# A change to a kernel

A Trainium2 kernel in raw Bass. Each change is traced through the code before it is run; then its result is given, and at the end why.

## The inputs

From the reference program:

~~~python
D_MODEL = 1024
BATCH = 1
SEQ = 256
DEPTH = 2
N_EVEN = (DEPTH + 1) // 2
N_ODD = DEPTH // 2
POOL_WINDOWS = (2, 4, 8, 16)
POOL_GROUPS = 4
POOL_WIDTH = D_MODEL // 2
POOL_GDIM = POOL_WIDTH // POOL_GROUPS
SGU_GROUPS = 4
SGU_WIDTH = D_MODEL // 2
SGU_GDIM = SGU_WIDTH // SGU_GROUPS
SGU_CHUNK = 128
EVEN_IN = POOL_WIDTH + 2 * SGU_WIDTH
EVEN_MIX = POOL_WIDTH + SGU_WIDTH
NSA_HEADS = 8
NSA_KV_GROUPS = 2
NSA_HPG = NSA_HEADS // NSA_KV_GROUPS
NSA_HEAD_DIM = 64
NSA_WIDTH = NSA_HEADS * NSA_HEAD_DIM
NSA_KV_WIDTH = NSA_KV_GROUPS * NSA_HEAD_DIM
CMP_BLOCK = 32
CMP_STRIDE = 16
CMP_HIDDEN = 128
SEL_BLOCK = 64
SEL_TOPK = 16
WINDOW = 512
Q_BLOCK = 128
FORCE_SCORE = 1.0e4
ROPE_THETA = 500000.0
ROPE_DIM = NSA_HEAD_DIM // 4
RET_HEADS = 4
RET_HEAD_DIM = 128
RET_WIDTH = RET_HEADS * RET_HEAD_DIM
RET_CHUNK = 128
RET_THETA = 10000.0
ODD_IN = NSA_WIDTH + 6 * NSA_KV_WIDTH + 3 * NSA_HEADS + 4 * RET_WIDTH
ODD_MIX = NSA_WIDTH + RET_WIDTH
NEG_INF = -1.0e30
N_MOD = 9
def setup_inputs(seed=0):
    out = dict(first_inputs(seed))
    for name, value in second_inputs(seed + 1).items():
        if name != "x":
            out[name + "_2"] = value
    return out
def setup_inputs(seed=0):
    import zlib
    import numpy as np
    out = dict(_drawn_inputs(seed))
    spreads = {}
    factors = {'ev_sgu_ln_g': 2.706,
     'ev_sgu_ln_b': 6.956,
     'od_cmp_k_pos': 8.0,
     'norm_g_2': 4.208,
     'da_subln_2': 8.0,
     'ga_q_norm_2': 8.0,
     'ga_k_norm_2': 8.0}
    for name, (base, spread) in spreads.items():
        noise = np.random.default_rng([zlib.crc32(name.encode()), seed]).standard_normal(out[name].shape)
        drawn = base * np.exp(spread * noise) if base else spread * noise
        out[name] = __import__('jax').numpy.asarray(drawn.astype(out[name].dtype))
    for name, factor in factors.items():
        out[name] = (out[name] * factor).astype(out[name].dtype)
    return out
~~~

## The kernel

This version passes the check below. Parts that the changes do not touch are left out, as marked.

~~~python
from collections import namedtuple
from contextlib import ExitStack
import numpy as np
import concourse.bass as bass
from concourse import mybir
P = 128
D = 1024
KD = D // P
T = 256
T2 = 2 * T
F = 2816
KF = F // P
# ... lines 13 to 32 left out
    for seg, (blocks, size, tiles) in enumerate(SEGMENTS):
# ... lines 34 to 61 left out
VEC_COLS = {}
# ... lines 63 to 68 left out
    VEC_COLS[_name] = (_at, _n)
# ... lines 70 to 81 left out
Mark = namedtuple("Mark", "sem n")
def build(nc, A, out):
    fp32, f32r, i32 = mybir.dt.float32, mybir.dt.float32r, mybir.dt.int32
    ACT, ALU, AX = mybir.ActivationFunctionType, mybir.AluOpType, mybir.AxisListType.X
    MUL, ADD, SUB = ALU.mult, ALU.add, ALU.subtract
    ds = bass.ds
    with ExitStack() as ctx:
        def sb(name, shape, dt=fp32):
            return ctx.enter_context(nc.sbuf_tensor(name, shape, dt))
        H = sb("H", [P, KD, T2])
        HN = [sb("HN_hi", [P, KD, T2], f32r), sb("HN_lo", [P, KD, T2], f32r)]
        Y = sb("Y", [P, KD, T2])
        WHI = [sb(f"whi{s}", [P, BLK], f32r) for s in range(2)]
        with ExitStack() as g:
            RAW = [g.enter_context(nc.sbuf_tensor(f"raw{s}", [P, BLK], fp32)) for s in range(SLOTS)]
        WLO = [sb(f"wlo{s}", [P, BLK], f32r) for s in range(SLOTS)]
        TMP = [sb(f"tmp{s}", [P, T2]) for s in range(2)]
        HALVES = [sb("half0", [P, 2 * T2]), sb("half1", [P, 2 * T2])]
        SQ = [HALVES[1][:, s * T2:(s + 1) * T2] for s in range(2)]
        ACC = sb("acc", [P, T2])
# ... lines 102 to 108 stand in the diff
                 g.enter_context(nc.sbuf_tensor("G_lo", [P, KF, T2], f32r))]
        ARENA = sb("ARENA", [P, 2 * KF * T2])
        BANK = [ctx.enter_context(nc.psum_tensor(f"bank{n}", [P, 512], fp32)) for n in range(8)]
# ... lines 112 to 118 stand in the diff
        block = ctx.enter_context(nc.Block())
        def vec(name, a=0, n=None):
            at, size = VEC_COLS[name]
            return VEC[:, at + a:at + (size if n is None else a + n)]
        ident, ones = vec("ident"), vec("ones")
        def carve():
            at = [0]
# ... lines 126 to 140 left out
        def program(pe=None, act=None, dve=None, pool=None, sp=None):
            count = dict.fromkeys(names, 0)
            NV, NS, NT, NG = nc.vector, nc.scalar, nc.tensor, nc.gpsimd
            def up(name, n=1):
                count[name] += n
                return Mark(sems[name], count[name])
            def now(name):
                return Mark(sems[name], count[name])
# ... lines 149 to 184 left out
                        holds[slot] = ("tile_done", DONE[base + b])
# ... lines 186 to 214 left out
                                sp.wait_ge(sems["tile_done"], lin(DONE, base + b + j - SLOTS, i))
# ... lines 216 to 222 left out
                            holds[(base + b - SLOTS + j) % SLOTS] = ("tile_done", DONE[base + b - SLOTS + j])
# ... lines 224 to 237 left out
                        .then_inc(sems["w_lo"], 1)
            def product(out, n, col, wk, x, k, kx, N, w, xp, start, stop):
                return NT.matmul(out[:, 0:N], (WHI[n % 2], WLO[n % SLOTS])[w][:, k * wk + col:k * wk + col + P],
                                 x[xp][:, kx, 0:N], start=start, stop=stop)
            def three(bank, N, n, x, col, kt, wk, x0=0, start=True, stop=True):
                steps = [(a, b, k) for a, b in ((0, 0), (0, 1), (1, 0)) for k in range(kt)]
# ... lines 244 to 315 stand in the diff
                dve.wait_ge(sems[f"half_in{h % 2}"], i * 16 * 2 * gemv + 16 * (base + gemv * t + h // 2 + 1))
                if h % 2 == 0:
                    need = base + gemv * t + h // 2 - 1
                    if need > 0:
                        dve.wait_ge(sems["ada_red"], i * 2 * gemv + need)
                for k in range(4):
                    for s in range(2):
                        at = 16 * (base + gemv * t) + 8 * h + 2 * k + s
# ... lines 324 to 331 left out
            def gemv_reduce(i, t, gemv, base):
                for a in range(gemv):
                    b = gemv * t + a
                    pe.wait_ge(sems["ada_sum"], i * 32 * gemv + 16 * (base + b + 1))
                    for m in range(2):
                        for s in range(2):
                            mm = NT.matmul(BANK[7][:, ds(i * 8 * gemv + (4 * b + 2 * m + s), 1)],
                                           (ACC, DIAG)[b % 2][:, s * T + m * P:s * T + (m + 1) * P], ones[:, 0:1],
# ... lines 340 to 375 stand in the diff
                    if (GU // 2 - 1) * gemv < planned:
                        gemv_reduce(0, GU // 2 - 1, gemv, base)
# ... lines 378 to 380 left out
                            act.wait_ge(sems["tile_done"], i * 8 + (DONE[n] - 1 + m))
# ... lines 382 to 384 left out
                        act.wait_ge(sems["tile_done"], lin(DONE, n + 1, i))
# ... lines 386 to 401 left out
                            dve.wait_ge(sems["tile_done"], i * 8 + (DONE[n + 1] - 1 + m))
# ... lines 403 to 415 left out
                if planned:
                    blocks = planned
                    up("ada_sum", 16 * blocks)
                    reduced, kept, halves_done = up("ada_red", blocks), up("ada_out"), now("ada_sum")
                    first = 2 * GEMV_AT[seg]
                    if on(dve, reduced):
                        NV.tensor_tensor(MOD[:, first:first + 2 * blocks, :], BANK[7][:, 0:4 * blocks].rearrange("p (a s) -> p a s", s=2),
                                         vec("ada_b")[:, first:first + 2 * blocks].unsqueeze(2).to_broadcast([P, 2 * blocks, 2]), ADD)\
                            .then_inc(kept.sem, 1)
                    for L, j, which in GAINS_AFTER[seg]:
# ... lines 426 to 432 stand in the diff
                    pe.wait_ge(hidden.sem, hidden.n - 2)
                    def body(i, n):
                        m = (n - n1) // 2
                        if m >= 2 or not isinstance(i, int):
                            pe.wait_ge(sems["evac"], i * 2 + (e1 + m - 1))
                        for s in range(2):
                            pe.wait_ge(sems["w_lo"], lin(range(1, NBLK + 1), n + s, i))
                            if m == 0 and s == 1:
# ... lines 441 to 465 stand in the diff
                    return False
                for m in marks:
                    if m is not None:
                        eng.wait_ge(*m)
                return True
            def bcast(ap, *shape):
                return ap.to_broadcast([P, *shape])
            filling = {}
            def fill_begin(seg, bank, *free):
                filling.update(blocks=FILLS[seg], at=0, bank=BANK[bank], free=free)
            def fill(products):
                for _ in range(products):
                    block, tile, k = filling["at"] // 16, filling["at"] // 8, filling["at"] % 8
                    if block >= len(filling["blocks"]):
                        return
                    if pe:
                        slot, loads = ADA_AT[filling["blocks"][block]]
                        if filling["at"] == 0:
                            for m in (*filling["free"], silu_c):
                                if m is not None:
                                    pe.wait_ge(*m)
                        if filling["at"] % 16 == 0:
                            pe.wait_ge(sems[f"w_in{slot}"], 16 * loads)
                        col = k * 2 * P + (tile % 2) * P
                        mm = NT.matmul(filling["bank"][:, 2 * tile:2 * tile + 2], RAW[slot][:, col:col + P], C[:, k, :],
                                       start=k == 0, stop=k == KD - 1)
                        if filling["at"] % 16 == 15:
                            mm.then_inc(sems["ada_used"], 1)
                    filling["at"] += 1
            def fill_end():
                fill(16 * len(filling["blocks"]))
                n = len(filling["blocks"])
                if not n:
                    return None
                done = up("ada_used", n)
                tiles = slice(2 * filling["blocks"][0], 2 * filling["blocks"][0] + 2 * n)
                kept = up("ada_out")
                if on(dve, done):
# ... lines 504 to 606 stand in the diff
                hi = up("hn_hi")
                if on(act, *ready):
                    NS.activation(HN[0][:, k, cols], src, ACT.Copy).then_inc(hi.sem, 1)
                lo = up("hn_lo")
# ... lines 611 to 613 left out
            def rope(tiles, rot, cos, sin, *ready, banks=(4, 5, 6, 7)):
                free = [None] * len(banks)
# ... lines 616 to 632 left out
            def tile_norm(items, gain, factor, ready, eps=vec("eps6"), banks=(5, 6)):
# ... lines 634 to 709 left out
                act.dma_start(VEC[:, :], A["vec"]).then_inc(in_vec.sem, 16)
# ... lines 711 to 716 left out
            C = SMALL[:, 48:64].rearrange("p (k s) -> p k s", s=2)
            if on(act, in_vec):
                NS.activation(SMALL[:, 48:64], vec("c"), ACT.Silu).then_inc(silu_c.sem, 1)
            for n in range(2):
                if act:
# ... lines 722 to 734 stand in the diff
            W1, W2 = piece(T), piece(T)
# ... lines 736 to 742 stand in the diff
                act.dma_start(SGUW, A["sgu_w"]).then_inc(in_tab.sem, 16)
# ... lines 744 to 749 stand in the diff
                NG.affine_select(out=SGUW, in_=SGUW, compare_op=ALU.is_ge, fill=0.0, base=0,
                                 pattern=[[0, 4], [1, P]], channel_multiplier=-1).then_inc(sguw.sem, 1)
            act_uv = up("act_step")
            if on(act, z):
                NS.activation(Z[:, 4:12, :], Z[:, 4:12, :], ACT.Gelu_apprx_tanh).then_inc(act_uv.sem, 1)
            last = z
# ... lines 756 to 821 left out
            for g in range(4):
                mm_done = up("pe_step")
                if on(pe, vt, sguw, mixed):
                    for c in range(2):
                        mm = NT.matmul(BANK[g][:, c * P:(c + 1) * P], VT[:, 2 * g + c, :], SGUW[:, g, :], start=True, stop=True)
                    mm.then_inc(mm_done.sem, 1)
                b1, b2 = up("dve_step"), up("dve_step")
                if on(dve, mm_done):
                    NV.tensor_tensor(DIFF[:, g, :].rearrange("p (c t) -> p c t", c=2), BANK[g][:, 0:T].rearrange("p (c t) -> p c t", c=2),
                                     SGUB[:, g, :].unsqueeze(1).to_broadcast([P, 2, P]), ADD).then_inc(b1.sem, 1)
                    dve.wait_ge(*b1)
# ... lines 833 to 842 stand in the diff
            piece = carve()
            Z = piece(28, T)
# ... lines 845 to 849 left out
            PB = [PBS[:, 2 * b:2 * b + 2] for b in range(3)]
            BLKS = PBS.rearrange("p a q -> p (a q)")[:, 0:32 * 30].rearrange("p (l n) -> p l n", l=32)
            COSN, SINN, COSR, SINR = (piece(T) for _ in range(4))
            HID = piece(4, 15)
            KCT, VC = piece(15), piece(P)
            VTOK = piece(4, P)
            GT = piece(2, 24)
            PC = [piece(15) for _ in range(3)]
            PT = [piece(5, P) for _ in range(2)]
# ... lines 859 to 1085 left out
            for hh in range(2):
# ... lines 1087 to 1091 left out
                if on(dve, tot):
                    NV.scalar_tensor_tensor(o2, BANK[4 + hh][:, :], -1.0 / P, o2, MUL, ADD).then_inc(cen.sem, 1)
            nrm = tile_norm([(RO[:, h, :], T, None) for h in range(4)], lambda h: vec("gn_g", h, 1), None, [cen], vec("eps5"), (5, 6))
            for h in range(4):
                gated = up("dve_step")
# ... lines 1097 to 1107 stand in the diff
                exps, mult, trans, copied, pv, kept = {}, {}, {}, {}, {}, {}
                last = len(unit_list)
                def small(at, u, n=2):
                    return SMALL[:, at + 2 * (u % 3):at + 2 * (u % 3) + n]
                NEGM, MAXM, SUM, CO = 0, 6, 24, 30
                for it in range(last + 3):
# ... lines 1114 to 1171 left out
                    if r >= 0:
# ... lines 1173 to 1175 left out
                        if on(pe, copied[r], kept.get(r - 1)):
                            for c in range(nk // P):
                                mm = NT.matmul(BANK[6][:, 0:P], V(k0 // P + c, v), PT[b][:, c * P:(c + 1) * P],
                                               start=c == 0, stop=c == nk // P - 1)
                            mm.then_inc(o.sem, 1)
                        if on(act, o):
# ... lines 1182 to 1188 stand in the diff
            PB = [piece(2, T2) for _ in range(3)]
            PT = [piece(T2) for _ in range(2)]
            CS = piece(2, T)
# ... lines 1192 to 1228 left out
            if on(dve, le):
                NV.tensor_tensor(LP[:, 4:5], LP[:, 3:4], LP[:, 2:3], SUB).then_inc(l4.sem, 1)
                dve.wait_ge(*l4)
                NV.tensor_scalar(LP[:, 5:6], LP[:, 4:5], -LAMBDA_INIT, None, ADD).then_inc(l5.sem, 1)
            both = (slice(0, 64), slice(64, P))
# ... lines 1234 to 1246 stand in the diff
            PB = [piece(2, T2) for _ in range(3)]
            PT = [piece(T2) for _ in range(2)]
            CS = piece(2, T)
# ... lines 1250 to 1253 left out
            first = here()
# ... lines 1255 to 1264 left out
            units = [(Z[:, 4 + h, :], Z[:, h // 4, :], h // 4, qt * P, 0, full, h) for h in range(8) for qt in range(2)]
            o = attend(units, float(np.float32(P ** -0.5)), lambda c, g: VTK[:, 2 * c + g, :], PB, PT, None, [roped, vt])
            his, los = [], []
# ... lines 1268 to 1276 stand in the diff
                for m in res:
                    sp.wait_ge(*m)
                sp.dma_start(out, H[:, :, 0:T]).then_inc(sems["stored"], 16)
                sp.wait_ge(sems["stored"], 16)
        @block.sync
        def _(eng):
            program(sp=eng)
        @block.gpsimd
        def _(eng):
# ... lines 1286 to 1333 left out
    count = np.stack([1.0 / np.minimum(np.arange(16) + 1, 2 ** (g + 1)) for g in range(4)]).reshape(1, 64)
    inv = 1.0 / f32(500000.0) ** (np.arange(0, 16, 2, dtype=f32) / f32(16))
# ... lines 1336 to 1338 left out
    inv = 1.0 / f32(10000.0) ** (np.arange(0, P, 2, dtype=f32) / f32(P))
# ... lines 1340 to 1344 left out
    I = {k: np.asarray(v) for k, v in inputs.items()}
# ... lines 1346 to 1364 left out
        mix_pre=by_feature(I["ln_mix_pre"]), mix_post=by_feature(I["ln_mix_post"]), ffn_pre=by_feature(I["ln_ffn_pre"]),
        ffn_post=by_feature(I["ln_ffn_post"]), norm_g=by_feature(I["norm_g_2"]), pool_scale=by_feature(I["ev_pool_scale"]),
# ... lines 1367 to 1370 left out
        eps6=np.full((P, 1), 1e-6, f32), eps5=np.full((P, 1), 1e-5, f32), f_nsa=tab["f_nsa"], f_ret=tab["f_ret"],
# ... lines 1372 to 1397 left out
~~~

## The check

Each version is built for the chip and then run in the instruction-level simulator with its race detector on. The run must end, and the outputs must be finite and agree with the reference within bounds. A version can fail by a data race, a semaphore race, a deadlock, NaN or inf, wrong values, a read of memory that it has not written, or a refusal by the build. The simulator fills memory that was never written with NaN and refuses most reads of bytes that still belong to an earlier tile.

## Change 1, to the kernel above

~~~diff
--- before.py
+++ after.py
@@ -102,7 +102,7 @@
         DIAG = sb("diag", [P, T2])
         VEC = sb("VEC", [P, NVEC])
         MOD = sb("MOD", [P, 144, 2])
-        GA = sb("GA", [P, 2, 6, KD, 2])
+        GA = sb("GA", [P, 2 * 6 * KD * 2])
         SMALL = sb("SMALL", [P, 64])
         with ExitStack() as g:
             G = [g.enter_context(nc.sbuf_tensor("G_hi", [P, KF, T2], f32r)),
@@ -112,7 +112,7 @@
         sems = {}
         names = ["w_in0", "w_in1", "w_in2", "w_in3", "half_in0", "half_in1", "gain", "ada_sum", "ada_red", "w_hi", "w_lo", "ada_used", "ada_out", "tile_done",
                  "evac", "gate_read", "up_done", "g_hi", "g_lo", "in_h", "in_ctx", "in_vec", "in_tab", "sq",
-                 "sq_sum", "total", "root", "rstd", "scaled", "hn_hi", "hn_lo", "resid", "act_c",
+                 "sq_sum", "total", "root", "rstd", "scaled", "hn_hi", "hn_lo", "normed", "gg", "gg_sum", "hg", "hg_sum", "resid", "act_c",
                  "pe_step", "act_step", "dve_step", "pool_step", "stored", "rows"]
         for n in names:
             sems[n] = ctx.enter_context(nc.semaphore(n))
@@ -244,72 +244,109 @@
                 for j, (a, b, k) in enumerate(steps):
                     mm = product(bank, n, col, wk, x, k, x0 + k, N, a, b, start and j == 0, stop and j == len(steps) - 1)
                 return mm
-            def first_pair(banks, N, n, ready):
-                for m in range(2):
-                    for k in range(KD):
-                        if m == 0:
-                            pe.wait_ge(*ready[0][k])
-                        for w in range(2):
-                            product(banks[m], n, m * P, 2 * P, HN, k, k, N, w, 0, k == 0 and w == 0, False)
-                for m in range(2):
-                    for k in range(KD):
-                        if m == 0:
-                            pe.wait_ge(*ready[1][k])
-                        mm = product(banks[m], n, m * P, 2 * P, HN, k, k, N, 0, 1, False, k == KD - 1)
-                    mm.then_inc(sems["tile_done"], 1)
+            def first_blocks(N, n, ready, after):
+                LAG = 3
+                for j in range(KD + LAG):
+                    for m in range(2):
+                        if j < KD:
+                            if m == 0:
+                                pe.wait_ge(*ready[0][j])
+                            for w in range(2):
+                                product(BANK[m], n, m * P, 2 * P, HN, j, j, N, w, 0, j == 0 and w == 0, False)
+                    for m in range(2):
+                        if 1 <= j <= KD:
+                            if m == 0:
+                                pe.wait_ge(*ready[1][j - 1])
+                            mm = product(BANK[m], n, m * P, 2 * P, HN, j - 1, j - 1, N, 0, 1, False, j == KD)
+                            if j == KD:
+                                mm.then_inc(sems["tile_done"], 1)
+                    if j == LAG:
+                        pe.wait_ge(sems["w_lo"], n + 2)
+                        if after is not None:
+                            pe.wait_ge(*after)
+                    for m in range(2):
+                        for w, xp in ((0, 0), (1, 0), (0, 1)) if j >= LAG else ():
+                            k = j - LAG
+                            mm = product(BANK[2 + m], n + 1, m * P, 2 * P, HN, k, k, N, w, xp, k == 0 and (w, xp) == (0, 0),
+                                         k == KD - 1 and xp == 1)
+                        if j == KD + LAG - 1:
+                            mm.then_inc(sems["tile_done"], 1)
+            YY, GG, HG = ACC, HALVES[0][:, 0:T2], HALVES[0][:, T2:2 * T2]
             def clear_sum(N):
                 z = up("dve_step")
                 if on(dve, held_acc[0]):
-                    NV.memset(ACC[:, 0:N], 0.0).then_inc(z.sem, 1)
+                    NV.memset(YY[:, 0:N], 0.0)
+                    NV.memset(HALVES[0][:, :], 0.0).then_inc(z.sem, 1)
                 return z
-            def add_square(i, s0, step, index, buf, N):
+            def add_square(i, s0, step, index, k, buf, N):
+                first = isinstance(i, int) and not index
                 dve.wait_ge(sems["sq"], i * step + (s0[0] + index + 1))
-                if index or not isinstance(i, int):
+                if not first:
                     dve.wait_ge(sems["sq_sum"], i * step + (s0[1] + index))
-                NV.tensor_tensor(ACC[:, 0:N], ACC[:, 0:N], SQ[buf][:, 0:N], ADD).then_inc(sems["sq_sum"], 1)
-            def put_out(i, s0, step, index, dst, bank, buf, N, squares):
-                if squares:
-                    if index >= 2 or not isinstance(i, int):
-                        act.wait_ge(sems["sq_sum"], i * step + (s0[1] + index - 1))
-                    NS.activation(SQ[buf][:, 0:N], bank[:, 0:N], ACT.Square).then_inc(sems["sq"], 1)
-                NS.activation(dst, bank[:, 0:N], ACT.Copy).then_inc(sems["evac"], 1)
+                NV.tensor_tensor(YY[:, 0:N], YY[:, 0:N], SQ[buf][:, 0:N], ADD).then_inc(sems["sq_sum"], 1)
+                dve.wait_ge(sems["evac"], i * step + (s0[2] + index + 1))
+                if not first:
+                    dve.wait_ge(sems["hg_sum"], i * step + (s0[1] + index))
+                NV.tensor_tensor(TMP[0][:, 0:N], H[:, k, 0:N], Y[:, k, 0:N], MUL).then_inc(sems["hg"], 1)
+                dve.wait_ge(sems["gg"], i * step + (s0[1] + index + 1))
+                NV.tensor_tensor(GG[:, 0:N], GG[:, 0:N], DIAG[:, 0:N], ADD).then_inc(sems["gg_sum"], 1)
+                dve.wait_ge(sems["hg"], i * step + (s0[1] + index + 1))
+                NV.tensor_tensor(HG[:, 0:N], HG[:, 0:N], TMP[0][:, 0:N], ADD).then_inc(sems["hg_sum"], 1)
+            def put_out(i, s0, step, index, dst, bank, buf, N, gains, k=None):
+                if gains is None:
+                    NS.activation(dst, bank[:, 0:N], ACT.Copy).then_inc(sems["evac"], 1)
+                    return
+                first = isinstance(i, int) and not index
+                if index >= 2 or not isinstance(i, int):
+                    act.wait_ge(sems["sq_sum"], i * step + (s0[1] + index - 1))
+                NS.activation(SQ[buf][:, 0:N], bank[:, 0:N], ACT.Square).then_inc(sems["sq"], 1)
+                if not first:
+                    act.wait_ge(sems["gg_sum"], i * step + (s0[1] + index))
+                for c, n, gain, _ in gains:
+                    op = NS.activation(DIAG[:, c:c + n], bank[:, c:c + n], ACT.Square, scale=gain(k))
+                op.then_inc(sems["gg"], 1)
+                for c, n, gain, _ in gains:
+                    op = NS.activation(Y[:, k if isinstance(k, int) else ds(k, 1), c:c + n], bank[:, c:c + n], ACT.Copy, scale=gain(k))
+                op.then_inc(sems["evac"], 1)
             def here():
                 return split[0], count["evac"]
-            def linear(blocks, N, dst, ready=(None,), squares=False, after=None, base=None):
-                (n0, e0), s0 = base or here(), (count["sq"], count["sq_sum"])
+            def linear(blocks, N, dst, ready=(None,), gains=None, after=None, base=None):
+                (n0, e0), s0 = base or here(), (count["sq"], count["sq_sum"], count["evac"])
+                squares = gains is not None
                 zero = clear_sum(N) if squares else None
                 def at(i, n, per=2):
                     return 2 * (n - n0)
-                if on(pe, after):
+                if on(pe, None if ready[0] else after):
                     def body(i, n):
+                        if n == n0 + 1 and isinstance(i, int) and ready[0] is not None:
+                            return
                         pe.wait_ge(sems["w_lo"], lin(range(1, NBLK + 1), n, i))
                         banks = [BANK[2 * ((n - n0) % 2) + m] for m in range(2)]
                         if n - n0 >= 2:
                             pe.wait_ge(sems["evac"], i * 8 + (e0 + at(i, n) - 2))
                         if n == n0 and isinstance(i, int) and ready[0] is not None:
-                            return first_pair(banks, N, n, ready)
+                            return first_blocks(N, n, ready, after)
                         for m in range(2):
                             three(banks[m], N, n, HN, m * P, KD, 2 * P).then_inc(sems["tile_done"], 1)
                     run(pe, blocks, 1, body, head=0 if base else 2)
-                if act:
+                if on(act, now("gain") if squares and count["gain"] else None):
                     def body(i, n):
                         for m in range(2):
                             t = at(i, n) + m
                             act.wait_ge(sems["tile_done"], i * 8 + (DONE[n] - 1 + m))
-                            put_out(i, s0, 8, t, dst[:, ds(i * 8 + t, 1), 0:N], BANK[2 * ((n - n0) % 2) + m], m, N, squares)
+                            put_out(i, s0, 8, t, dst[:, ds(i * 8 + t, 1), 0:N], BANK[2 * ((n - n0) % 2) + m], m, N, gains, t)
                         split_hi(i, n + 2)
                     run(act, blocks, 1, body, head=0 if base else 2)
                 if on(dve, zero):
                     def body(i, n):
                         if squares:
                             for m in range(2):
-                                add_square(i, s0, 8, at(i, n) + m, m, N)
+                                add_square(i, s0, 8, at(i, n) + m, at(i, n) + m, m, N)
                         split_lo(i, n + 2)
                     run(dve, blocks, 1, body, head=0 if base else 2)
                 split[0] += blocks
-                if squares:
-                    up("sq", 2 * blocks)
-                    up("sq_sum", 2 * blocks)
+                for x in SUMS if squares else ():
+                    up(x, 2 * blocks)
                 return up("evac", 2 * blocks)
             def gemv_half(i, t, h, gemv, base):
                 acc, dst = (t * gemv + h // 2) % 2, (ACC, DIAG)
@@ -340,36 +377,35 @@
                                            start=True, stop=True)
                     mm.then_inc(sems["ada_red"], 1)
             def adaln_gain(L, j, which, mods):
+                at = (6 * L + 3 * which + j) * 2 * KD
                 row, n = 3 * j + 1 + which, 2 * j + which
                 mod = MOD[:, 72 * L + 8 * row:72 * L + 8 * row + 8, :]
                 g = vec("norm_g", (6 * L + n) * KD, KD).unsqueeze(2).to_broadcast([P, KD, 2])
                 done = up("gain")
                 if on(dve, mods):
-                    NV.scalar_tensor_tensor(GA[:, L, 3 * which + j], mod, (0.5, 1.0, 0.5)[j] if which else 1.0, g,
+                    NV.scalar_tensor_tensor(GA[:, at:at + 2 * KD].rearrange("p (k s) -> p k s", s=2), mod, (0.5, 1.0, 0.5)[j] if which else 1.0, g,
                                             MUL if which else ADD, MUL).then_inc(done.sem, 1)
                 return done
-            def ffn(N, ready, after=None, seg=None):
+            SUMS = ("sq", "sq_sum", "gg", "gg_sum", "hg", "hg_sum")
+            def ffn(N, gains, ready, after=None, seg=None):
                 gemv, planned = PER_PAIR, GEMV.get(seg, 0)
                 n0 = split[0]
                 g0, u0, h0, l0 = (count[x] for x in ("gate_read", "up_done", "g_hi", "g_lo"))
                 base = count["ada_red"]
                 if planned and sp:
-                    sp.wait_ge(*now("total"))
+                    sp.wait_ge(*now("hn_hi"))
                     next(loader, None)
                 if pe:
                     def body(i, n):
+                        if n == n0:
+                            pe.wait_ge(sems["w_lo"], n + 1)
+                            return first_blocks(N, n, ready, after)
                         for s in range(2):
                             if s == 0 and n > n0 and (n - n0 - 2) // 2 * gemv < planned:
                                 gemv_reduce(i, (n - n0) // 2 - 1, gemv, base)
                             pe.wait_ge(sems["w_lo"], lin(range(1, NBLK + 1), n + s, i))
                             if n > n0:
                                 pe.wait_ge(sems["up_done" if s else "gate_read"], i * 4 + ((u0 if s else g0) + n - n0))
-                            elif s:
-                                if after is not None:
-                                    pe.wait_ge(*after)
-                            if n == n0 and s == 0:
-                                first_pair(BANK[0:2], N, n, ready)
-                                continue
                             for m in range(2):
                                 three(BANK[2 * s + m], N, n + s, HN, m * P, KD, 2 * P).then_inc(sems["tile_done"], 1)
                     run(pe, GU, 2, body, head=1)
@@ -426,7 +462,7 @@
                         kept = adaln_gain(L, j, which, kept)
                     if act:
                         act.wait_ge(*halves_done)
-                n1, e1, s0 = split[0], count["evac"], (count["sq"], count["sq_sum"])
+                n1, e1, s0 = split[0], count["evac"], (count["sq"], count["sq_sum"], count["evac"])
                 zero = clear_sum(N)
                 if pe:
                     pe.wait_ge(*now("gate_read"))
@@ -441,25 +477,26 @@
                                 pe.wait_ge(*hidden)
                             three(BANK[m % 2], N, n + s, G, 0, HALF, P, s * HALF, s == 0, s == 1).then_inc(sems["tile_done"], 1)
                     run(pe, DOWN, 2, body, head=1)
-                if act:
+                if on(act, hidden, now("gain") if count["gain"] else None):
                     NS.activation(SMALL[:, 47:48], vec("eps6"), ACT.Sqrt)
                     def body(i, n):
                         m = (n - n1) // 2
                         act.wait_ge(sems["tile_done"], lin(DONE, n, i))
                         split_hi(i, n + 2)
                         act.wait_ge(sems["tile_done"], lin(DONE, n + 1, i))
-                        put_out(i, s0, 2, m, Y[:, ds(i * 2 + m, 1), 0:N], BANK[m % 2], m % 2, N, True)
+                        put_out(i, s0, 2, m, None, BANK[m % 2], m % 2, N, gains, m if isinstance(i, int) else i * 2 + m)
                         split_hi(i, n + 3)
                     run(act, DOWN, 2, body, head=1)
                 if on(dve, zero):
                     def body(i, n):
                         split_lo(i, n + 2)
-                        add_square(i, s0, 2, (n - n1) // 2, (n - n1) // 2 % 2, N)
+                        m = (n - n1) // 2
+                        add_square(i, s0, 2, m, m if isinstance(i, int) else ds(i * 2 + m, 1), m % 2, N)
                         split_lo(i, n + 3)
                     run(dve, DOWN, 2, body, head=1)
                 split[0] += DOWN
-                up("sq", KD)
-                up("sq_sum", KD)
+                for x in SUMS:
+                    up(x, KD)
                 return up("evac", KD)
             def on(eng, *marks):
                 if eng is None:
@@ -504,103 +541,146 @@
                     NV.tensor_tensor(MOD[:, tiles, :], filling["bank"][:, 0:4 * n].rearrange("p (a s) -> p a s", s=2),
                                      vec("ada_b")[:, tiles].unsqueeze(2).to_broadcast([P, 2 * n, 2]), ADD).then_inc(kept.sem, 1)
                 return kept
-            def inverse_root(N, total, sums, out_bank, at, fills):
+            def inverse_root(N, total, sums, at, *ready):
                 c = N // P
-                root = up("root")
-                if on(act, total):
-                    NS.activation(SMALL[:, at:at + c], sums[:, 0:c], ACT.Sqrt, bias=vec("eps6"), scale=1.0 / D).then_inc(root.sem, 1)
-                inv = up("rstd")
+                root, inv = up("root"), up("rstd")
+                if on(act, total, *ready):
+                    NS.activation(SMALL[:, at:at + c], sums, ACT.Sqrt, bias=vec("eps6"), scale=1.0 / D).then_inc(root.sem, 1)
                 if on(dve, root):
                     NV.reciprocal(SMALL[:, at:at + c], SMALL[:, at:at + c]).then_inc(inv.sem, 1)
-                diag = up("dve_step")
+                return inv
+            def spread_out(N, at, buf, out_bank, inv):
+                diag, spread = up("dve_step"), up("pe_step")
                 if on(dve, inv):
-                    for j in range(c):
-                        op = NV.tensor_scalar(DIAG[:, j * P:(j + 1) * P], ident, SMALL[:, at + j:at + j + 1], None, MUL)
+                    for j in range(N // P):
+                        op = NV.tensor_scalar(buf[:, j * P:(j + 1) * P], ident, SMALL[:, at + j:at + j + 1], None, MUL)
                     op.then_inc(diag.sem, 1)
-                fill(fills)
-                spread = up("pe_step")
                 if on(pe, diag):
-                    NT.matmul(out_bank[:, 0:N], ones, DIAG[:, 0:N], start=True, stop=True).then_inc(spread.sem, 1)
+                    NT.matmul(out_bank[:, 0:N], ones, buf[:, 0:N], start=True, stop=True).then_inc(spread.sem, 1)
                 return spread
+            RMS_Y, RMS_H, T1, T2C, HH = 32, 36, 24, 28, 40
+            def add_up(buf, N, bank, at, *ready):
+                total = up("total")
+                if on(pe, *ready):
+                    for c in range(N // P):
+                        mm = NT.matmul(bank[:, at + c:at + c + 1], buf[:, c * P:(c + 1) * P], ones[:, 0:1], start=True, stop=True)
+                    mm.then_inc(total.sem, 1)
+                return total
+            def square_sum(c0, N, *ready):
+                s0, t0 = count["sq"], count["total"]
+                free = now("sq_sum")
+                if on(act, *ready):
+                    for k in range(KD):
+                        if k >= 2:
+                            act.wait_ge(sems["total"], t0 + k - 1)
+                        NS.activation(SQ[k % 2][:, 0:N], H[:, k, c0:c0 + N], ACT.Square).then_inc(sems["sq"], 1)
+                if pe:
+                    for k in range(KD):
+                        pe.wait_ge(sems["sq"], s0 + k + 1)
+                        for c in range(N // P):
+                            mm = NT.matmul(BANK[4][:, c:c + 1], SQ[k % 2][:, c * P:(c + 1) * P], ones[:, 0:1],
+                                           start=k == 0 and c == 0, stop=k == KD - 1, skip_group_check=True)
+                        mm.then_inc(sems["total"], 1)
+                up("sq", KD)
+                total, kept = up("total", KD), up("dve_step")
+                if on(dve, total):
+                    NV.tensor_copy(SMALL[:, HH + c0 // P:HH + (c0 + N) // P], BANK[4][:, 0:N // P]).then_inc(kept.sem, 1)
+                return kept
             def norms(N, post, n_pre, pre, ready, seg):
-                fill_begin(seg, 3, *ready) if seg is not None else filling.update(blocks=[], at=0)
+                fill_begin(seg, 7, *ready) if seg is not None else filling.update(blocks=[], at=0)
+                if pe and count["ada_out"]:
+                    pe.wait_ge(*now("ada_out"))
                 if dve and count["gain"]:
                     dve.wait_ge(*now("gain"))
-                resid = None
+                known = ready[-1]
                 if post:
-                    total = up("total")
-                    if on(pe, now("sq_sum"), *ready):
-                        for c in range(N // P):
-                            mm = NT.matmul(BANK[6][:, c:c + 1], ACC[:, c * P:(c + 1) * P], ones[:, 0:1], start=True, stop=True)
-                        mm.then_inc(total.sem, 1)
+                    c = N // P
+                    total = add_up(YY, N, BANK[6], 0, now("sq_sum"), *ready)
                     held_acc[0] = total
-                    rs = inverse_root(N, total, BANK[6], BANK[7], 32, 8)
-                    fill(16)
-                    c0, r0 = count["scaled"], count["resid"]
-                    if on(dve, rs, *ready):
+                    inv = inverse_root(N, total, BANK[6][:, 0:c], RMS_Y, *ready)
+                    if pre:
+                        add_up(GG, N, BANK[4], 0, now("gg_sum"))
+                        total = add_up(HG, N, BANK[4], 4, now("hg_sum"))
+                        held_acc[0] = total
+                    rs_y = spread_out(N, RMS_Y, DIAG, BANK[7], inv)
+                    if pre:
+                        a1, a2, a3, a4, a5 = (up("dve_step") for _ in range(5))
+                        rms, hh = SMALL[:, RMS_Y:RMS_Y + c], SMALL[:, HH:HH + c]
+                        t1, t2 = SMALL[:, T1:T1 + c], SMALL[:, T2C:T2C + c]
+                        if on(dve, total):
+                            NV.tensor_tensor(t1, BANK[4][:, 4:4 + c], rms, MUL).then_inc(a1.sem, 1)
+                            NV.tensor_tensor(t2, BANK[4][:, 0:c], rms, MUL).then_inc(a2.sem, 1)
+                            dve.wait_ge(*a1)
+                            NV.scalar_tensor_tensor(hh, t1, 2.0, hh, MUL, ADD).then_inc(a3.sem, 1)
+                            dve.wait_ge(*a2)
+                            NV.tensor_tensor(t2, t2, rms, MUL).then_inc(a4.sem, 1)
+                            dve.wait_ge(*a4)
+                            NV.tensor_tensor(hh, hh, t2, ADD).then_inc(a5.sem, 1)
+                        known = a5
+                if not pre:
+                    last = up("resid", KD)
+                    c0, r0 = count["scaled"], last.n - KD
+                    if on(dve, rs_y, *ready):
                         for k in range(KD + 1):
                             if k < KD:
                                 if k >= 2:
                                     dve.wait_ge(sems["resid"], r0 + k - 1)
-                                for c, n, gain, shift in post:
-                                    op = NV.scalar_tensor_tensor(TMP[k % 2][:, c:c + n], Y[:, k, c:c + n], gain(k), BANK[7][:, c:c + n], MUL, MUL)
-                                op.then_inc(sems["scaled"], 1)
+                                NV.tensor_tensor(TMP[k % 2][:, 0:N], Y[:, k, 0:N], BANK[7][:, 0:N], MUL).then_inc(sems["scaled"], 1)
                             if k:
                                 dve.wait_ge(sems["scaled"], c0 + k)
                                 NV.tensor_tensor(H[:, k - 1, 0:N], H[:, k - 1, 0:N], TMP[(k - 1) % 2][:, 0:N], ADD)\
                                     .then_inc(sems["resid"], 1)
                     up("scaled", KD)
-                    resid = Mark(sems["resid"], r0)
-                    up("resid", KD)
-                if not pre:
-                    return [now("resid")]
-                squares, sums = count["sq"], count["total"]
-                if on(act, *ready):
-                    for k in range(KD):
-                        if post:
-                            act.wait_ge(resid.sem, resid.n + k + 1)
-                        if k >= 2:
-                            act.wait_ge(sems["total"], sums + k - 1)
-                        NS.activation(SQ[k % 2][:, 0:n_pre], H[:, k, 0:n_pre], ACT.Square).then_inc(sems["sq"], 1)
-                for k in range(KD):
-                    if pe:
-                        pe.wait_ge(sems["sq"], squares + k + 1)
-                        for c in range(n_pre // P):
-                            mm = NT.matmul(BANK[4][:, c:c + 1], SQ[k % 2][:, c * P:(c + 1) * P], ones[:, 0:1],
-                                           start=k == 0 and c == 0, stop=k == KD - 1, skip_group_check=True)
-                        mm.then_inc(sems["total"], 1)
-                up("sq", KD)
-                total = up("total", KD)
-                rs = inverse_root(n_pre, total, BANK[4], BANK[5], 36, 8)
-                c0, h0, l0 = count["scaled"], count["hn_hi"], count["hn_lo"]
-                if on(dve, rs, *ready):
-                    for k in range(KD):
-                        for c, n, gain, shift in pre:
-                            op = NV.scalar_tensor_tensor(Y[:, k, c:c + n], H[:, k, c:c + n], gain(k), BANK[5][:, c:c + n], MUL, MUL)
-                        op.then_inc(sems["scaled"], 1)
+                    return [last]
+                inv = inverse_root(n_pre, known, SMALL[:, HH:HH + n_pre // P], RMS_H)
+                rs_h = spread_out(n_pre, RMS_H, SQ[1], BANK[5], inv)
+                kept = fill_end()
+                c0, r0, n0, h0, l0 = (count[x] for x in ("scaled", "resid", "normed", "hn_hi", "hn_lo"))
+                if on(dve, *ready):
+                    if post:
+                        dve.wait_ge(*rs_y)
+                    for j in range(KD + 4):
+                        if post and j < KD:
+                            if j >= 2:
+                                dve.wait_ge(sems["resid"], r0 + j - 1)
+                            NV.tensor_tensor(TMP[j % 2][:, 0:N], Y[:, j, 0:N], BANK[7][:, 0:N], MUL).then_inc(sems["scaled"], 1)
+                        k = j - 1
+                        if post and 0 <= k < KD:
+                            dve.wait_ge(sems["scaled"], c0 + k + 1)
+                            NV.tensor_tensor(H[:, k, 0:N], H[:, k, 0:N], TMP[k % 2][:, 0:N], ADD).then_inc(sems["resid"], 1)
+                        k = j - 2
+                        if 0 <= k < KD:
+                            if k == 0:
+                                dve.wait_ge(*rs_h)
+                            if post:
+                                dve.wait_ge(sems["resid"], r0 + k + 1)
+                            for c, n, gain, shift in pre:
+                                op = NV.scalar_tensor_tensor(Y[:, k, c:c + n], H[:, k, c:c + n], gain(k), BANK[5][:, c:c + n], MUL, MUL)
+                            op.then_inc(sems["normed"], 1)
+                        k = j - 4
+                        if k >= 0:
+                            dve.wait_ge(sems["hn_hi"], h0 + k + 1)
+                            for c, n, gain, shift in pre:
+                                t, hi = Y[:, k, c:c + n], HN[0][:, k, c:c + n].bitcast(fp32)
+                                if shift is None:
+                                    op = NV.tensor_tensor(HN[1][:, k, c:c + n], t, hi, SUB)
+                                else:
+                                    op = NV.scalar_tensor_tensor(HN[1][:, k, c:c + n], t, shift(k), hi, ADD, SUB)
+                            op.then_inc(sems["hn_lo"], 1)
                 if act:
                     for k in range(KD):
-                        act.wait_ge(sems["scaled"], c0 + k + 1)
+                        act.wait_ge(sems["normed"], n0 + k + 1)
                         for c, n, gain, shift in pre:
                             if shift is None:
                                 op = NS.activation(HN[0][:, k, c:c + n], Y[:, k, c:c + n], ACT.Copy)
                             else:
                                 op = NS.activation(HN[0][:, k, c:c + n], Y[:, k, c:c + n], ACT.Identity, bias=shift(k))
                         op.then_inc(sems["hn_hi"], 1)
-                kept = fill_end()
-                if dve:
-                    for k in range(KD):
-                        dve.wait_ge(sems["hn_hi"], h0 + k + 1)
-                        for c, n, gain, shift in pre:
-                            t, hi = Y[:, k, c:c + n], HN[0][:, k, c:c + n].bitcast(fp32)
-                            if shift is None:
-                                op = NV.tensor_tensor(HN[1][:, k, c:c + n], t, hi, SUB)
-                            else:
-                                op = NV.scalar_tensor_tensor(HN[1][:, k, c:c + n], t, shift(k), hi, ADD, SUB)
-                        op.then_inc(sems["hn_lo"], 1)
-                up("scaled", KD)
-                up("hn_hi", KD)
-                up("hn_lo", KD)
+                if post:
+                    up("scaled", KD)
+                    up("resid", KD)
+                for x in ("normed", "hn_hi", "hn_lo"):
+                    up(x, KD)
                 return [[Mark(sems["hn_hi"], h0 + k + 1) for k in range(KD)],
                         [Mark(sems["hn_lo"], l0 + k + 1) for k in range(KD)], kept]
             def keep_split(src, k, cols, *ready):
@@ -722,13 +802,15 @@
                     split_hi(0, n)
                 if dve:
                     split_lo(0, n)
+            def column(ap, first, step, k):
+                return ap[:, first + step * k:first + step * k + 1] if isinstance(k, int) else ap[:, ds(k * step + first, 1)]
             def gain1(name, layer):
-                return [(0, T, lambda k: vec(name, layer * KD + k, 1), None)]
+                return [(0, T, lambda k: column(VEC, VEC_COLS[name][0] + layer * KD, 1, k), None)]
             def pre(L, j, seqs=2):
-                return [(T * s, T, lambda k, s=s: GA[:, L, j, k, s:s + 1], lambda k, s=s: MOD[:, 72 * L + 24 * j + k, s:s + 1])
+                return [(T * s, T, lambda k, s=s: column(GA, ((L * 6 + j) * KD) * 2 + s, 2, k), lambda k, s=s: MOD[:, 72 * L + 24 * j + k, s:s + 1])
                         for s in range(seqs)]
             def post(L, j, seqs=2):
-                return [(T * s, T, lambda k, s=s: GA[:, L, 3 + j, k, s:s + 1], None) for s in range(seqs)]
+                return [(T * s, T, lambda k, s=s: column(GA, ((L * 6 + 3 + j) * KD) * 2 + s, 2, k), None) for s in range(seqs)]
             piece = carve()
             Z = piece(12, T)
             DIFF = piece(4, T)
@@ -736,7 +818,8 @@
             POOLW, SGUW, SGUB = piece(4, P), piece(4, P), piece(4, P)
             COUNT = piece(4, 16)
             VT = piece(8, P)
-            x = norms(T, None, T, gain1("mix_pre", 0), [in_h, in_vec], 0)
+            hh = square_sum(0, T, in_h, in_vec)
+            x = norms(T, None, T, gain1("mix_pre", 0), [hh], 0)
             in_tab = up("in_tab", 64)
             if act:
                 act.dma_start(POOLW, A["pool_w"]).then_inc(in_tab.sem, 16)
@@ -744,6 +827,7 @@
                 act.dma_start(SGUB, A["sgu_b"]).then_inc(in_tab.sem, 16)
                 act.dma_start(COUNT, A["tab_count"].rearrange("p (a b) -> p a b", a=4)).then_inc(in_tab.sem, 16)
             z = linear(6, T, Z, x, after=x[2])
+            square_sum(T, T, in_ctx, z)
             fill_begin(1, 6, z)
             sguw = up("pool_step")
             if on(pool, in_tab):
@@ -833,10 +917,10 @@
                     NV.tensor_tensor(DIFF[:, g, :], DIFF[:, g, :], Z[:, 4 + g, :], MUL).then_inc(b2.sem, 1)
                 mixed = keep_split(DIFF[:, g, :], 4 + g, slice(0, T), b2)
                 fill(16)
-            kept = fill_end()
-            y = linear(4, T, Y, [None], squares=True, after=mixed)
+            adaln_gain(0, 0, 0, fill_end())
+            y = linear(4, T, Y, [None], gain1("mix_post", 0), after=mixed)
             x = norms(T, gain1("mix_post", 0), T, gain1("ffn_pre", 0), [y], 2)
-            y = ffn(T, x, x[2])
+            y = ffn(T, gain1("ffn_post", 0), x, x[2])
             x = norms(T, gain1("ffn_post", 0), T, gain1("mix_pre", 1), [y], 4)
             if STOP == "L0":
                 return finish(sp, [now("resid")])
@@ -1097,11 +1181,10 @@
                 if on(dve, nrm, sg):
                     NV.tensor_tensor(RO[:, h, :], RO[:, h, :], Z[:, 22 + h, :], MUL).then_inc(gated.sem, 1)
                 mixed = keep_split(RO[:, h, :], 4 + h, slice(0, T), gated)
-            y = linear(4, T, Y, [None], squares=True, after=mixed)
+            y = linear(4, T, Y, [None], gain1("mix_post", 1), after=mixed)
             x = norms(T, gain1("mix_post", 1), T, gain1("ffn_pre", 1), [y], 6)
-            gains = adaln_gain(0, 0, 0, x[2])
-            y = ffn(T, x, x[2])
-            x = norms(T, gain1("ffn_post", 1), T2, pre(0, 0), [y, gains, in_ctx], 8)
+            y = ffn(T, gain1("ffn_post", 1), x, x[2])
+            x = norms(T, gain1("ffn_post", 1), T2, pre(0, 0), [y], 8)
             if STOP == "L1":
                 return finish(sp, [now("resid")])
             def attend(unit_list, scale, V, PB, PT, neg_lam, ready, fills=0):
@@ -1182,7 +1265,7 @@
                             NS.activation(Y[:, dest, q0:q0 + P], BANK[6][:, 0:P], ACT.Copy).then_inc(ke.sem, 1)
                         pv[r], kept[r] = o, ke
                 return ke
-            y = ffn(T2, x, x[2], 8)
+            y = ffn(T2, post(0, 0), x, x[2], 8)
             piece = carve()
             Z = piece(24, T2)
             VTK = piece(32, P)
@@ -1234,13 +1317,13 @@
             units = [(Z[:, h, :], Z[:, 8 + h, :], h, qt * P, 0 if qt < 2 else T, both, h) for h in range(8) for qt in range(4)]
             o = attend(units, 0.125, lambda c, h: VTK[:, 16 * (h // 4) + 4 * c + h % 4, :], PB, PT, LP[:, 5:6], [roped, vt, l5])
             x = tile_norm([(Y[:, h, :], T2, h) for h in range(8)], lambda h: vec("subln"), 1.0 - LAMBDA_INIT, [o])
-            y = linear(4, T2, Y, x, squares=True)
+            y = linear(4, T2, Y, x, post(0, 1))
             x = norms(T2, post(0, 1), T2, pre(0, 2), [y], 12)
-            y = ffn(T2, x, x[2], 12)
+            y = ffn(T2, post(0, 2), x, x[2], 12)
             x = norms(T2, post(0, 2), T2, pre(1, 0), [y], 14)
             if STOP == "L2":
                 return finish(sp, [now("resid")])
-            y = ffn(T2, x, None, 14)
+            y = ffn(T2, post(1, 0), x, None, 14)
             piece = carve()
             Z = piece(12, T2)
             VTK = piece(8, P)
@@ -1268,9 +1351,9 @@
             for h in range(8):
                 los.append(keep_split(Y[:, h, 0:T], h, slice(0, T), o))
                 his.append(now("hn_hi"))
-            y = linear(4, T, Y, [his, los], squares=True)
+            y = linear(4, T, Y, [his, los], post(1, 1, 1))
             x = norms(T, post(1, 1, 1), T, pre(1, 2, 1), [y], 18)
-            y = ffn(T, x)
+            y = ffn(T, post(1, 2, 1), x)
             finish(sp, norms(T, post(1, 2, 1), None, None, [y], None))
         def finish(sp, res):
             if sp:
~~~

### Trace

1. Diff in order.
- GA becomes flat, 192 columns. Seven semaphores are named, of which five are new sums/normed.
- `first_pair` becomes `first_blocks`: BANK[0..3], blocks n and n+1, lag 3.
- YY=ACC; GG and HG are the halves of HALVES[0]. `clear_sum`, `add_square` and `put_out` gain DIAG, TMP[0] and a Y that carries the gain.
- `linear` and `ffn` take gains and call `first_blocks`; ffn's sp wait moves to `hn_hi`.
- `norms` is rebuilt: the sum of H² lives in SMALL[40:44], the fill moves from BANK[3] to BANK[7], and the DVE loop is interleaved.
- `square_sum` is called twice; `adaln_gain(0,0,0)` moves from segment 6 to the end of segment 1's fill.

2. GA addressing. `at = (6*L + 3*which + j)*16`; `pre` reads `(L*6+j)*16 + s + 2k`, `post` reads `(L*6+3+j)*16 + s + 2k`. For L=1, j=2, which=1: at=176, last column 191. All agree, in bounds.

3. `first_blocks`, KD=8, LAG=3, j from 0 to 10. At j=0 BANK[0], BANK[1] start with HN_hi. At j=1 the lo product of k=0 follows `ready[1][0]`. At j=3 block n+1 begins with k=0, whose hi and lo were both awaited by j=1. At j=8 the lo product of k=7 closes both banks with two `tile_done`; at j=10 BANK[2], BANK[3] close with two more. The order 0,1,2,3 is the old one. Per k the products are (0,0),(1,0),(0,1), the same three.

4. Could `w_lo, n + 2` at j=3 deadlock? Blocks n and n+1 are split by the previous stage's `split_hi(i, n+2)` and `n+3`, or by the initial `for n in range(2)`. Neither needs this stage's output. In `linear`, the body at n0+1 returns; in `ffn`, the pair's second block is covered. No cycle. Can BANK[2], BANK[3] still be read, since they now start earlier? `ready[0][0]` already follows the whole earlier stage's evacuation through y or o.

5. `put_out` against `add_square`. Index 0: ACT writes SQ[0], DIAG (`gg`), Y (`evac`). DVE waits sq, adds YY; waits evac, writes TMP[0]; waits gg, adds GG; waits hg, adds HG. Index 1: ACT waits `gg_sum` 1 before DIAG; DVE waits `hg_sum` 1 before TMP[0]. Index 7: the waits are 7. The GG read-after-write is covered because gg 8 is issued after gg_sum 7. Counts gg, hg and their sums share base s0[1]: all five move only through SUMS, by 8 each stage, so the base fits. `evac` has its own s0[2].

6. First DIAG write by ACT against PE's old reads? After gemv, the reduce matmuls precede the down matmuls on PE, and the Trainium skill's TensorE page has matmuls completing in program order; ACT waits `tile_done`. In ordinary stages DVE awaited rs_y before ACT's hn_hi. Closed.

7. HALVES[0]: the memset waits `held_acc[0]`, which is HG's total, later on PE than GG's. The next gemv DMA waits the last `hn_hi`, which follows normed, rs_h, a5 and that total. SQ[1], used as rs_h's diagonal, is read before normed. Ordered.

8. The algebra. Y holds g·y. New |h|² = hh + 2·rms·Σh·g·y + rms²·Σ(g·y)². The code makes t1=HG·rms, hh += 2·t1, t2=GG·rms², hh += t2. DVE waits a1, a2 and a4 lie before their reads; a4's count includes a3. Correct. The context columns 42:44 come from the second `square_sum`; stages with N=T update only 40:42.

9. SMALL overlap? T1 24:28, T2C 28:32, RMS_Y 32:36, RMS_H 36:40, HH 40:44, eps 47, C 48:64. `attend` uses 0:12 and 24:36, which are scratch between norms. HH must live through every stage; other uses of 40:44 would be in lines left out.

10. Interleaved loop. j=0: TMP[0]. j=1: TMP[1], H[0]. j=2: waits resid r0+1, TMP[0], H[1], then rs_h and Y[0]. j=4: waits hn_hi h0+1, which ACT gives after normed 1. j=11: lo of k=7. Y[k] is overwritten only after resid k+1, which follows its scaled read. ACT needs only normed. No cycle.

11. BANK[7] holds both the fill and rs_y. In a stage with `post`, does `fill_end` overwrite rs_y after `spread_out` and before DVE's multiplication? Yes, if FILLS is non-empty there. FILLS is left out. Segment 0 has no post, so it is harmless there; later norms wait `ada_out`. Only non-empty fills in segments 2 to 18 would give wrong values, and the printed lines do not show any.

12. The moved `adaln_gain(0,0,0)` reads MOD tiles 8:16. They must be filled by segment 1. The old mark was x[2] of segment 6. The list of blocks is left out; the printed lines prove no missing write.

13. `square_sum(T, T, in_ctx, z)`: BANK[4] accumulates with one start at k=0, c=0. On the Trainium skill's PSUM page that clears bits, so column 1's first matmul overwrites. ACT waits z, SQ's earlier readers are past. DVE copies BANK[4] after total. The next PE use of BANK[4] in segment 1 is in omitted lines; its order against that copy is not visible.

14. Legality. An activation with a [P,1] scale operand is allowed per the skill's ScalarE page, and Copy and Square run on PSUM input. `ds(i*2+m, 1)` yields a one-wide middle axis on H and Y against a flat TMP; earlier code evacuated into such a slice. BANK[6] sums are read by ACT after total, BANK[4] by DVE, each tensor_tensor with one PSUM input. `skip_group_check` is unchanged in use.

15. Forecast. The riskiest new access is BANK[7]'s double duty, closed only if fills stay out of post stages; next are the moved gain and the BANK[4] copy. GG, HG, DIAG and TMP are all closed by counted waits. No printed line shows a failure, so a pass is the likelier result, with wrong values as the main alternative.

Verdict before the run: it passes the check (chance of passing: 64 in 100).

### Result

The version passed the check.

## Why change 1 passed

A near version failed with a data race:

~~~text
RaceCondition: Single-core race (core 0)
READ(GA) without proper synchronization with prior op WRITE(GA) which is DVE instruction #1301, but this READ is only synchronized with DVE instructions through #1299.
Prior Instruction I-6810 : DVE TensorScalarPtr wait:S[ada_out]>=3 out=[dt.float32@GA_set+48:[[192, 128], [1, 16]]] in=[dt.float32@MOD_set+32:[[288, 128], [1, 16]], 0.5, dt.float32@VEC_set+72:[[985, 128], [1, 8], [0, 2]]] op0=AluOpType.mult reverse0=False op1=AluOpType.mult reverse1=False apply_transpose=False is_tensor_scalar_addr=False is_scalar_tensor_tensor=True is_tensor_tensor_scan=False negate_second_output=False  update:S[gain]++1
[cut]
~~~

From that version to this one:

~~~diff
--- before.py
+++ after.py
@@ -330,5 +330,5 @@
                             three(banks[m], N, n, HN, m * P, KD, 2 * P).then_inc(sems["tile_done"], 1)
                     run(pe, blocks, 1, body, head=0 if base else 2)
-                if act:
+                if on(act, now("gain") if squares and count["gain"] else None):
                     def body(i, n):
                         for m in range(2):
@@ -378,4 +378,5 @@
                     mm.then_inc(sems["ada_red"], 1)
             def adaln_gain(L, j, which, mods):
+                at = (6 * L + 3 * which + j) * 2 * KD
                 row, n = 3 * j + 1 + which, 2 * j + which
                 mod = MOD[:, 72 * L + 8 * row:72 * L + 8 * row + 8, :]
@@ -383,5 +384,5 @@
                 done = up("gain")
                 if on(dve, mods):
-                    NV.scalar_tensor_tensor(GA[:, (6 * L + 3 * which + j) * KD * 2:][:, 0:KD * 2].rearrange("p (k s) -> p k s", s=2), mod, (0.5, 1.0, 0.5)[j] if which else 1.0, g,
+                    NV.scalar_tensor_tensor(GA[:, at:at + 2 * KD].rearrange("p (k s) -> p k s", s=2), mod, (0.5, 1.0, 0.5)[j] if which else 1.0, g,
                                             MUL if which else ADD, MUL).then_inc(done.sem, 1)
                 return done
@@ -477,5 +478,5 @@
                             three(BANK[m % 2], N, n + s, G, 0, HALF, P, s * HALF, s == 0, s == 1).then_inc(sems["tile_done"], 1)
                     run(pe, DOWN, 2, body, head=1)
-                if on(act, hidden):
+                if on(act, hidden, now("gain") if count["gain"] else None):
                     NS.activation(SMALL[:, 47:48], vec("eps6"), ACT.Sqrt)
                     def body(i, n):
~~~

The change makes ScalarE read GA early. In `put_out` the gain is now an activation operand, `scale=gain(k)`, while the matmul result is evacuated. For `post(L, j)` that gain is a GA column which VectorE writes in `adaln_gain` with `.then_inc(done.sem, 1)` on `gain`. Before the change, the post gain was read by VectorE in `norms`, after `dve.wait_ge(*now("gain"))`; that wait does not hold ScalarE.

The line that keeps it right is `if on(act, hidden, now("gain") if count["gain"] else None):` in `ffn`; `linear` has the like, `if on(act, now("gain") if squares and count["gain"] else None):`. The mark is taken after `adaln_gain` has run in program order, so it covers every gain counted so far.

The near version has `if on(act, hidden):` and `if act:` there. Its message shows a write of 16 GA elements at +48 with factor 0.5 and `S[gain]++1`. If +48 counts elements, that is `at = 48`: L=0, which=1, j=0, the columns of `post(0, 0)`. The unsynchronized reader is cut off; it is likely the ScalarE scale read in `ffn(T2, post(0, 0), x, x[2], 8)`. The rule comes from the message and code: a read on another engine must be synchronized with the writing engine's instructions through the write, here by a wait on a `gain` count that includes it.

On a chip. No chip run of this version is shown, and a pass in the simulator leaves that open.

The trace in hindsight. The forecast was right, but the trace never met the risk that the near version shows. Steps 2 and 14 check GA's addressing and that a [P,1] scale is legal; no step asks which wait puts VectorE's GA write before ScalarE's new read, and the two `now("gain")` waits are never quoted.

False: step 1, "Seven semaphores are named": the diff adds five names, `normed`, `gg`, `gg_sum`, `hg` and `hg_sum`; that five are new is true.

Steps 9, 11, 12 and 13 rested on left-out lines; the pass settles their doubts for the simulator only.

To carry over. When a change moves the read of a per-partition operand to another engine, look for a wait on that engine for the operand's writer; the old reader's wait does not carry over.
